# A change to a kernel

A Trainium2 kernel in raw Bass. Each change is traced through the code before it is run; then its result is given, and at the end why.

## The inputs

From the reference program:

~~~python
D_MODEL = 1024
BATCH = 1
SEQ = 512
DEPTH = 1
NORM_EPS = 1e-6
NEG_INF = -1e30
TOP_BONUS = 1e9
NUM_BUCKETS = 32
T5_MAX_DISTANCE = 128
NSA_HEADS = 8
NSA_KV_GROUPS = 2
NSA_HEAD_DIM = 64
CMP_LEN = 32
CMP_STRIDE = 16
SEL_BLOCK = 64
SEL_TOPK = 16
WINDOW = 512
NSA_Q_BLOCK = 128
NSA_WIDTH = NSA_HEADS * NSA_HEAD_DIM
NSA_KV_WIDTH = NSA_KV_GROUPS * NSA_HEAD_DIM
N_NSA_BRANCH = 3
GLA_HEADS = 4
GLA_KEY_DIM = 64
GLA_VAL_DIM = 128
GLA_GATE_RANK = 16
GLA_GATE_TAU = 16.0
GLA_CHUNK = 64
MOBA_HEADS = 8
MOBA_HEAD_DIM = 64
MOBA_BLOCK = 256
MOBA_TOPK = 3
MOBA_Q_BLOCK = 32
MOBA_WIDTH = MOBA_HEADS * MOBA_HEAD_DIM
N_BRANCHES = 3
FFN_HIDDEN = ((8 * D_MODEL + 3 * 256 - 1) // (3 * 256)) * 256
D_IN = sum(SPLIT_SIZES)
kernel_name = 'hybrid_nsa_gla_moba_block'
_drawn_inputs = setup_inputs
def setup_inputs(seed: int = 0) -> dict:
    key = jax.random.key(seed)
    ks = jax.random.split(key, 22)
    L, dk = DEPTH, NSA_HEAD_DIM
    def nrm(k, shape, scale):
        return jax.random.normal(k, shape, jnp.float32) * scale
    return {
        'x': nrm(ks[0], (BATCH, SEQ, D_MODEL), 1.0),
        'rel_bias': nrm(ks[1], (NUM_BUCKETS, NSA_HEADS + MOBA_HEADS), 0.2),
        'norm_mix_pre': 1.0 + nrm(ks[2], (L, D_MODEL), 0.02),
        'norm_mix_post': 1.0 + nrm(ks[3], (L, D_MODEL), 0.02),
        'norm_ffn_pre': 1.0 + nrm(ks[4], (L, D_MODEL), 0.02),
        'norm_ffn_post': 1.0 + nrm(ks[5], (L, D_MODEL), 0.02),
        'w_in': nrm(ks[6], (L, D_MODEL, D_IN), D_MODEL ** -0.5),
        'nsa_pe_k': nrm(ks[7], (L, CMP_LEN, dk), 0.1),
        'nsa_pe_v': nrm(ks[8], (L, CMP_LEN, dk), 0.1),
        'nsa_cmp_k_w1': nrm(ks[9], (L, CMP_LEN * dk, dk), (CMP_LEN * dk) ** -0.5),
        'nsa_cmp_k_w2': nrm(ks[10], (L, dk, dk), dk ** -0.5),
        'nsa_cmp_v_w1': nrm(ks[11], (L, CMP_LEN * dk, dk), (CMP_LEN * dk) ** -0.5),
        'nsa_cmp_v_w2': nrm(ks[12], (L, dk, dk), dk ** -0.5),
        'gla_gate_w2': nrm(ks[13], (L, GLA_GATE_RANK, GLA_HEADS * GLA_KEY_DIM), GLA_GATE_RANK ** -0.5),
        'gla_gate_b': nrm(ks[14], (L, GLA_HEADS * GLA_KEY_DIM), 0.1),
        'gla_norm': 1.0 + nrm(ks[15], (L, GLA_VAL_DIM), 0.02),
        'w_branch_a': nrm(ks[16], (L, NSA_WIDTH, D_MODEL), NSA_WIDTH ** -0.5),
        'w_branch_b': nrm(ks[17], (L, GLA_HEADS * GLA_VAL_DIM, D_MODEL), (GLA_HEADS * GLA_VAL_DIM) ** -0.5),
        'w_branch_c': nrm(ks[18], (L, MOBA_WIDTH, D_MODEL), MOBA_WIDTH ** -0.5),
        'w_out': nrm(ks[19], (L, D_MODEL, D_MODEL), D_MODEL ** -0.5),
        'w_ffn_in': nrm(ks[20], (L, D_MODEL, 2 * FFN_HIDDEN), D_MODEL ** -0.5),
        'w_ffn_out': nrm(ks[21], (L, FFN_HIDDEN, D_MODEL), FFN_HIDDEN ** -0.5),
    }
def setup_inputs(seed=0):
    import zlib
    import numpy as np
    out = dict(_drawn_inputs(seed))
    spreads = {}
    factors = {'norm_mix_post': 3.635,
     'norm_ffn_pre': 3.462,
     'norm_ffn_post': 16.234,
     'nsa_pe_k': 34.768,
     'gla_norm': 3.809,
     'rel_bias': 2.716,
     'nsa_pe_v': 4.48}
    for name, (base, spread) in spreads.items():
        noise = np.random.default_rng([zlib.crc32(name.encode()), seed]).standard_normal(out[name].shape)
        drawn = base * np.exp(spread * noise) if base else spread * noise
        out[name] = jnp.asarray(drawn.astype(out[name].dtype))
    for name, factor in factors.items():
        out[name] = (out[name] * factor).astype(out[name].dtype)
    return out
~~~

## The kernel

This version passes the check below. Parts that the changes do not touch are left out, as marked.

~~~python
from contextlib import ExitStack
import numpy as np
import concourse.bass as bass
from concourse import mybir
F32 = mybir.dt.float32
F32R = mybir.dt.float32r
BF16 = mybir.dt.bfloat16
U16 = mybir.dt.uint16
U8 = mybir.dt.uint8
ALU = mybir.AluOpType
ACT = mybir.ActivationFunctionType
AX = mybir.AxisListType
P = 128
SEQ, D = 512, 1024
NT = SEQ // P
KD = D // P
HID = 2816
NF = HID // P
EPS = 1e-6
MASKED = -1e30
CHUNK = 1024
RAW_SLOTS, SPLIT_SLOTS = 4, 2
A_Q, A_KC, A_VC, A_KS, A_VS, A_KW, A_VW, A_G = 0, 512, 640, 768, 896, 1024, 1152, 1280
B_Q, B_K, B_V, B_R, B_LR = 1304, 1560, 1816, 2328, 2840
# ... lines 25 to 34 left out
C_OUT = C_BR + N_GATES // 2
C_FIN = C_OUT + 8
C_FOUT = C_FIN + 2 * NF
# ... lines 38 to 80 left out
def program(nc, wpack, small_d, rows_d, mask_d, x_d, out_d):
    ctx = ExitStack()
    with ctx:
        def sem(name):
            return ctx.enter_context(nc.semaphore(name))
        bank = [ctx.enter_context(nc.psum_tensor(f"bank{i}", [P, 512], F32)) for i in range(8)]
# ... lines 87 to 91 left out
        wh = at(48, "w_hi", [P, SPLIT_SLOTS, CHUNK], F32R)
        wl = at(56, "w_lo", [P, SPLIT_SLOTS, CHUNK], F32R)
# ... lines 94 to 98 left out
        stat = at(69.5, "stat", [P, 96])
        minus_half = at(69.875, "minus_half", [P, 4])
        gsq = at(70, "gsq", [P, 512])
        headones = stat[:, 80:82]
# ... lines 103 to 118 left out
        xs = at(112, "xs", [P, NT, D])
# ... lines 120 to 156 left out
        xr = at(88, "xr", [P, NT, D])
        wpost = at(104, "wpost", [P, D])
        wfpre = at(108, "wfpre", [P, D])
        x1 = at(128, "x1", [P, NT, D])
        xn = at(144, "xn", [P, 2, D])
        junk = at(152, "junk", [P, 512])
        junk_x = at(154, "junk_x", [P, D])
        wfpost = at(160, "wfpost", [P, D])
        extra = {}
        for name, first, kib in (("out", C_OUT + 4, 72), ("gate0", C_FIN, 168), ("gate1", C_FIN + 2, 184)):
# ... lines 167 to 170 left out
        act = at(72, "act", [P, NF, SEQ])
        ash = at(116, "as_hi", [P, 2, SEQ], F32R)
        asl = at(120, "as_lo", [P, 2, SEQ], F32R)
        silu = at(124, "silu", [P, 2, SEQ])
        small_in, mask_in = sem("small_in"), sem("mask_in")
        x_in = [sem(f"x_in{t}") for t in range(NT)]
        xr_in, posts_in, wfpost_in, stored = sem("xr_in"), sem("posts_in"), sem("wfpost_in"), sem("stored")
# ... lines 178 to 180 left out
        w_used = sem("w_used")
# ... lines 182 to 208 left out
        bias_far, s_full, s_max, s_exp = sem("bias_far"), sem("s_full"), sem("s_max"), sem("s_exp")
        s_rcp, s_prob, t_full, pv_done = sem("s_rcp"), sem("s_prob"), sem("t_full"), sem("pv_done")
        t_hi, t_lo = sem("t_hi"), sem("t_lo")
        head_part, head_sum = sem("head_part"), sem("head_sum")
        head_hi, head_lo = sem("head_hi"), sem("head_lo")
        gl_copied, p_full = sem("gl_copied"), sem("p_full")
# ... lines 215 to 220 stand in the diff
        f_sig, f_free, a_hi, a_lo = sem("f_sig"), sem("f_free"), sem("a_hi"), sem("a_lo")
        z_full, z_sq, z_ms, z_rstd, out_ready = (sem("z_full"), sem("z_sq"), sem("z_ms"), sem("z_rstd"),
                                                 sem("out_ready"))
        block = ctx.enter_context(nc.Block())
        def landed(eng, slot, turn):
            eng.wait_ge(w_in[slot], 16 * (turn + 1))
# ... lines 227 to 231 left out
        def split_weights(c):
            return extra.get(c) or (wh[:, c % SPLIT_SLOTS, :], wl[:, c % SPLIT_SLOTS, :])
        def slot_free(eng, c):
            if c in (C_OUT + 4, C_OUT + 5, C_FIN, C_FIN + 1):
                eng.wait_ge(pv_done, len(UNITS))
            elif c in (C_FIN + 2, C_FIN + 3):
                eng.wait_ge(d_ml, KD)
            elif c in (C_OUT + 6, C_OUT + 7):
                eng.wait_ge(w_used, c - 3)
            elif c in (C_FIN + 4, C_FIN + 5):
                eng.wait_ge(w_used, C_OUT + 8)
            else:
                eng.wait_ge(w_used, c - SPLIT_SLOTS + 1)
        def single_out(eng, c):
            eng.wait_ge(s_free[SINGLE[c] % 2], SINGLE[c] // 2 + 1)
        def tile_done(eng, c, group, t):
            if t < NT - 1:
                eng.wait_ge(tm_done, 3 * group + t + 1)
            else:
                eng.wait_ge(w_used, c + 1)
        def y_part_done(eng, t, half):
            if 2 * t + half < 2 * NT - 1:
                eng.wait_ge(y_full, 2 * t + half + 1)
            else:
                eng.wait_ge(w_used, C_OUT + 8)
# ... lines 257 to 321 left out
        def attention_act(sa, hi):
            sa.wait_ge(near_out, 16)
            for u in range(STEPS):
# ... lines 325 to 349 left out
                if u % 4 == 1 and 0 <= u // 4 - 1 < N_GATES:
                    f = u // 4 - 1
                    sa.wait_ge(w_used, C_GATE + f + 1)
# ... lines 353 to 355 left out
                    hi(C_GATE + f + 2)
        def transposed_lo(ve, t):
            for half in range(2):
                ve.wait_ge(n_hi, 2 * t + half + 1)
                ve.tensor_tensor(hl[:, 4 * half:4 * half + 4, P * t:P * t + P],
                                 bank[4 * half + t][:, :].rearrange("p (k c) -> p k c", k=4),
                                 hh[:, 4 * half:4 * half + 4, P * t:P * t + P].bitcast(F32),
                                 ALU.subtract).then_inc(n_lo, 1)
        def compressed_scores(ve, link):
            aux_out(ve, "cbias")
            by_head = cmpb[:, :, :].rearrange("p q (a r) -> p (q a) r", a=2)
            for t in range(NT):
# ... lines 368 to 370 left out
                link(ve.tensor_tensor(mine, both[:, :, 0, :], by_head[:, :, 24 - 8 * t:56 - 8 * t], ALU.add))
                ve.tensor_tensor(mine, mine, both[:, :, 1, :], ALU.add).then_inc(tm_free[t], 1)
# ... lines 373 to 386 left out
            ve.tensor_tensor(pcs[:, :, :], pcs[:, :, :], cst[:, 3, :].unsqueeze(2).broadcast_to([P, 32, 32]),
                             ALU.mult).then_inc(cs_prob, 1)
        def attention_dve(ve, link, lo):
            ve.wait_ge(ob_out, 32)
            ve.wait_ge(near_out, 16)
            for u in range(STEPS):
                if u < len(UNITS):
# ... lines 394 to 401 left out
                    ve.tensor_tensor_reduce(probs(u), score_bank(u)[:, 0:n], fullb[:, k % 2, 512 - n:512],
                                            -1.0, 3e38, ALU.add, ALU.min, stat_of(u, 0)).then_inc(s_max, 1)
# ... lines 404 to 407 left out
                if u % 4 == 0 and 0 <= H < len(PASSES):
# ... lines 409 to 415 left out
                    else:
                        g = 3 * head_column(n) + (1 if br == "s" else 2)
                        link(ve.reciprocal(mine[:, 3, :], mine[:, 1, :]))
                        ve.tensor_tensor(mine[:, 2, :], mine[:, 3, :], gate[:, :, g], ALU.mult).then_inc(s_rcp, 1)
# ... lines 420 to 428 left out
                if n is not None:
                    part = head_rows(n)[0]
                    ve.wait_ge(head_part, n + 1)
                    ve.tensor_tensor(part, output_bank(n)[0:64, :], part, ALU.add).then_inc(head_sum, 1)
# ... lines 433 to 455 left out
        def attention_pe(te, mm, three):
# ... lines 457 to 462 left out
            for u in range(STEPS):
                if u < len(UNITS):
                    br, n, i = UNITS[u]
                    cols, m = slice(P * i, P * i + P), P * (i + 1)
# ... lines 467 to 471 left out
                    mm(score_bank(u)[:, 0:m], query(n)[:, cols], k2[:, 0:m], start=True, stop=False)
                    mm(score_bank(u)[:, 0:m], query(n)[:, cols], k1[:, 0:m], start=False, stop=True).then_inc(s_full, 1)
# ... lines 474 to 501 left out
                if u < len(UNITS):
# ... lines 503 to 509 left out
                    for k in (2 * r, 2 * r + 1):
                        last = three(gate_bank(f)[:, :], wh[:, c % 2, k * P:k * P + P], wl[:, c % 2, k * P:k * P + P],
                                     hh[:, k, :], hl[:, k, :], k == 0, k == KD - 1)
                    if r == UNITS_PER_GATE - 1:
                        last.then_inc(w_used, 1)
        @block.sync
        def _(sp):
# ... lines 517 to 593 left out
            sp.dma_start(xr[:, :, :], x_d.rearrange("(t p) d -> p t d", p=P)).then_inc(xr_in, 16)
            sp.dma_start(wpost[:, :], rows_d[0, :, :]).then_inc(posts_in, 16)
# ... lines 596 to 604 left out
            for c in range(C_OUT + RAW_SLOTS, C_FIN + 4 + RAW_SLOTS):
                fetch(c)
            first = C_FIN + 4 + RAW_SLOTS
            with sp.Fori(0, (N_CHUNKS - first) // RAW_SLOTS) as i:
                for j in range(RAW_SLOTS):
                    c = first + j
                    sp.wait_ge(w_lo_dve, i * RAW_SLOTS + (c - RAW_SLOTS + 1 - C_MERGE))
                    sp.dma_start(raw[:, c % RAW_SLOTS, :],
                                 wpack[bass.ds(i * RAW_SLOTS + c, 1), :, :].rearrange("o p n -> (o p) n")
                                 ).then_inc(w_in[c % RAW_SLOTS], 16)
            for c in range(first + (N_CHUNKS - first) // RAW_SLOTS * RAW_SLOTS, N_CHUNKS):
# ... lines 616 to 624 stand in the diff
            pool.memset(tri[:, :], 1.0 / 16).then_inc(zeros_ready, 1)
            pool.memset(minus_half[:, :], -0.5).then_inc(zeros_ready, 1)
            pool.memset(flip[:, :], 0.0).then_inc(zeros_ready, 1)
            pool.wait_ge(zeros_ready, 4)
            pool.affine_select(out=ident[:, :], in_=ident[:, :], compare_op=ALU.not_equal, fill=1.0, base=0,
                               pattern=[[-1, P]], channel_multiplier=1).then_inc(const_ready, 1)
# ... lines 631 to 637 left out
            for t in range(NT):
                pool.wait_ge(ms_ready, t + 1)
                pool.tensor_tensor(stat[:, 4 + t:5 + t], stat[:, t:t + 1], minus_half[:, 0:1], ALU.pow).then_inc(rstd_ready, 1)
            def lo(c):
                s, b = c % RAW_SLOTS, c % SPLIT_SLOTS
                n = WIDTH.get(STRAIGHT[c][0], CHUNK)
                landed(pool, s, c // RAW_SLOTS)
                pool.wait_ge(w_hi, c + 1)
                pool.tensor_tensor(wl[:, b, 0:n], raw[:, s, 0:n], wh[:, b, 0:n].bitcast(F32),
                                   ALU.subtract).then_inc(w_lo_pool, 1)
            def scale(u):
                n = P * (UNITS[u][2] + 1)
                pool.wait_ge(s_rcp, u // 4 + 1)
                pool.tensor_tensor(probs(u), probs(u), stat_of(u, 2).broadcast_to([P, n]), ALU.mult).then_inc(s_prob, 1)
# ... lines 652 to 655 left out
            lo(0)
            lo(1)
            for c in range(C_MERGE):
                if c + 2 < C_MERGE:
                    lo(c + 2)
# ... lines 661 to 663 left out
                if 0 <= k < NT:
                    pool.wait_ge(o_ms, k + 1)
                    pool.tensor_tensor(stat[:, 32 + 4 * k:36 + 4 * k], stat[:, 16 + 4 * k:20 + 4 * k],
# ... lines 667 to 675 left out
            def y_power(t):
                pool.wait_ge(y_ms, t + 1)
                pool.tensor_tensor(stat[:, 8 + t:9 + t], stat[:, 4 + t:5 + t], minus_half[:, 0:1],
                                   ALU.pow).then_inc(y_rstd, 1)
            def x_power(t):
                pool.wait_ge(x_ms, t + 1)
                pool.tensor_tensor(stat[:, 24 + t:25 + t], stat[:, 20 + t:21 + t], minus_half[:, 0:1],
# ... lines 683 to 686 left out
            for t in range(NT):
                pool.wait_ge(z_ms, t + 1)
                pool.tensor_tensor(stat[:, 40 + t:41 + t], stat[:, 36 + t:37 + t], minus_half[:, 0:1],
                                   ALU.pow).then_inc(z_rstd, 1)
        @block.scalar
        def _(sa):
            sa.dma_start(lmask[:, :, :], mask_d[:, :, :]).then_inc(mask_in, 16)
            def hi(c):
                s = c % RAW_SLOTS
                n = WIDTH.get(STRAIGHT[c][0], CHUNK) if c < C_MERGE else CHUNK
                landed(sa, s, c // RAW_SLOTS)
                if c >= SPLIT_SLOTS:
                    slot_free(sa, c)
                sa.activation(split_weights(c)[0][:, 0:n], raw[:, s, 0:n], ACT.Copy).then_inc(w_hi, 1)
            for i, t in enumerate((1, 3)):
                sa.wait_ge(x_in[t], 16)
                sa.activation(gr[:, 2 * i:2 * i + 2, :].rearrange("p a b -> p (a b)"), xs[:, t, :], ACT.Square,
                              accum_out=stat[:, 12 + t:13 + t]).then_inc(sq_act, 1)
            hi(0)
            sa.wait_ge(small_in, 16)
            for k in range(KD):
# ... lines 708 to 710 left out
                if k == 1:
                    hi(1)
# ... lines 713 to 715 left out
            for c in range(C_MERGE):
                kind, j = STRAIGHT[c]
                hi(c + 2)
                ps = single_bank(c) if c in SINGLE else None
                done = s_free[SINGLE[c] % 2] if c in SINGLE else None
                if c in SINGLE:
                    sa.wait_ge(w_used, c + 1)
# ... lines 723 to 743 left out
                elif kind == "br" and j == 3:
                    for t in range(NT):
                        tile_done(sa, c, 1, t)
                        sa.activation(gr[:, t, :], bank[t][:, :], ACT.Silu).then_inc(tm_free[t], 1)
# ... lines 748 to 809 left out
            attention_act(sa, hi)
            for s in range(N_GATES):
# ... lines 812 to 816 left out
                if s % 2 == 0 and s > 0:
                    hi(C_BR + s // 2 + 1)
# ... lines 819 to 821 left out
            for m in range(1, 8):
                hi(C_OUT + m)
            hi(C_FIN)
            hi(C_FIN + 1)
            def y_squares(t, half):
                y_part_done(sa, t, half)
                if 2 * t + half > 0:
                    sa.wait_ge(y_sq, 2 * t + half)
                sa.activation(junk[:, :], bank[4 * (1 - half) + t][:, :], ACT.Square,
                              accum_out=stat[:, 48 + 2 * t + half:49 + 2 * t + half]).then_inc(y_sq, 1)
            def x_squares(t):
                if t > 0:
                    sa.wait_ge(x_sq, t)
                sa.wait_ge(x1_ready, t + 1)
                sa.activation(junk_x[:, :], x1[:, t, :], ACT.Square,
                              accum_out=stat[:, 28 + t:29 + t]).then_inc(x_sq, 1)
            y_squares(0, 0)
            hi(C_FIN + 2)
            y_squares(0, 1)
            hi(C_FIN + 3)
            y_squares(1, 0)
            x_squares(0)
            y_squares(1, 1)
            y_squares(2, 0)
            x_squares(1)
            transposed_hi(sa, 0)
            y_squares(2, 1)
            y_squares(3, 0)
# ... lines 850 to 867 stand in the diff
                        if part == 1:
                            sa.wait_ge(w_used, i * 4 + C_FIN + 2 * f + 1)
                            sa.wait_ge(f_free, i * 2 + f + 1)
                            sa.activation(silu[:, f - 2, :], bank[2 * f - 4][:, :], ACT.Silu).then_inc(f_sig, 1)
                        sa.wait_ge(w_in[c % RAW_SLOTS], i * 16 + 16 * (c // RAW_SLOTS + 1))
                        sa.wait_ge(w_used, i * 4 + c - SPLIT_SLOTS + 1)
                        sa.activation(wh[:, c % 2, :], raw[:, c % RAW_SLOTS, :], ACT.Copy).then_inc(w_hi, 1)
            def act_hi(k):
                sa.wait_ge(f_free, k + 3)
# ... lines 877 to 886 stand in the diff
                    sa.wait_ge(w_used, i * 4 + c - 1)
                    sa.activation(ash[:, k % 2, :], act[:, bass.ds(i * 4 + k, 1), :].rearrange("p o n -> p (o n)"),
                                  ACT.Copy).then_inc(a_hi, 1)
                    sa.wait_ge(w_in[c % RAW_SLOTS], i * 16 + 16 * (c // RAW_SLOTS + 1))
                    sa.activation(wh[:, c % 2, :], raw[:, c % RAW_SLOTS, :], ACT.Copy).then_inc(w_hi, 1)
            for k in range(20, NF):
# ... lines 893 to 904 stand in the diff
            def link(ins):
                chain[0] += 1
                ins.then_inc(dchain, 1)
                ve.wait_ge(dchain, chain[0])
            def x_sum(t):
                ve.wait_ge(x_in[t], 16)
                link(ve.tensor_tensor_reduce(gv[:, t:t + 2, :].rearrange("p a b -> p (a b)"), xs[:, t, :],
                                             xs[:, t, :], 1.0, 0.0, ALU.mult, ALU.add, stat[:, 12 + t:13 + t]))
            def x_average(t):
                if t % 2:
                    ve.wait_ge(sq_act, t // 2 + 1)
                ve.tensor_scalar(stat[:, t:t + 1], stat[:, 12 + t:13 + t], 1.0 / D, EPS, ALU.mult,
                                 ALU.add).then_inc(ms_ready, 1)
            def x_scale(t):
                ve.wait_ge(rstd_ready, t + 1)
                ve.tensor_scalar(xs[:, t, :], xs[:, t, :], stat[:, 4 + t:5 + t], None, ALU.mult).then_inc(xn_ready, 1)
# ... lines 921 to 931 left out
            for k in range(KD):
                ve.wait_ge(h_hi, k + 1)
                ve.scalar_tensor_tensor(out=hl[:, k, :], in0=input_bank(k)[:, :], scalar=small[:, S_PRE + k:S_PRE + k + 1],
                                        in1=hh[:, k, :].bitcast(F32), op0=ALU.mult,
                                        op1=ALU.subtract).then_inc(h_lo, 1)
            def lo(c):
                high, low = split_weights(c)
                ve.wait_ge(w_hi, c + 1)
                ve.tensor_tensor(low, raw[:, c % RAW_SLOTS, :], high.bitcast(F32), ALU.subtract).then_inc(w_lo_dve, 1)
# ... lines 941 to 969 left out
            def gla_mul(l):
# ... lines 971 to 978 left out
                ve.tensor_tensor(z[:, :, 0, :], z[:, :, 0, :], level_view(gk[:, :], s)[:, :, 0, :],
                                 ALU.mult).then_inc(z_ready, 1)
                for odd in range(2):
                    rows = slice(64 * odd, 64 * odd + 64)
                    later = "p (g n u s) -> p g n u s"
                    ve.tensor_tensor(qblock[rows, l % 2, :, odd, :].rearrange("p g (n s) -> p g n s", s=s),
                                     zz[rows, l % 2, :].rearrange(later, g=8, u=2, s=s)[:, :, :, 1, :],
                                     gq[rows, :].rearrange(later, g=8, u=2, s=s)[:, :, :, 1, :],
                                     ALU.mult).then_inc(z_ready, 1)
# ... lines 988 to 1009 left out
            for c in range(C_MERGE):
# ... lines 1011 to 1013 left out
                if kind == "agl":
                    aux_full(ve, "gates")
                    g2 = gate[:, :, :].rearrange("p t g -> p (t g)")
                    ve.tensor_scalar(g2, aux_bank("gates")[:, 0:96], 1.0, None, ALU.add).then_inc(aux_free[0], 1)
                    aux_out(ve, "gates")
                    ve.reciprocal(g2, g2).then_inc(gate_ready, 1)
                elif kind in ("kc", "vc"):
                    kv = 0 if kind == "kc" else 1
                    ve.wait_ge(w_used, c + 1)
# ... lines 1023 to 1026 left out
                    for odd, g in KX_PARTS:
                        dst, src = kx_part(kxl, ps, kv, odd, g)
                        ins = ve.tensor_tensor(dst, src, kx_part(kxh, ps, kv, odd, g)[0].bitcast(F32), ALU.subtract)
                    ins.then_inc(done, 1)
                elif kind in ("w1k", "w1v"):
                    kv = 0 if kind == "w1k" else 1
                    ve.wait_ge(w_used, c + 1)
                    link(ve.tensor_copy(ghid[:, 4, kv:kv + 1], ps[0:64, 64:65]))
                    ve.tensor_scalar(ghid[:, 0, 64 * kv:64 * kv + 64], ps[0:64, 0:64], ghid[:, 4, kv:kv + 1], None,
                                     ALU.add).then_inc(done, 1)
                elif kind in ("ks", "kw", "aq", "cq", "ck"):
                    order = [x for x in STRAIGHT if x[0] in ("ks", "kw", "aq", "cq", "ck")]
                    first, second, factor = stacked(kind, j)
                    for half, (hi_, lo_, of) in enumerate((first, second)):
                        ve.wait_ge(s_hi, 8 + 2 * order.index((kind, j)) + half + 1)
                        ins = ve.scalar_tensor_tensor(out=lo_, in0=of(ps), scalar=factor, in1=hi_.bitcast(F32),
                                                      op0=ALU.mult, op1=ALU.subtract)
                    ins.then_inc(done, 1)
# ... lines 1045 to 1054 left out
                if c == 2:
                    for k in range(2):
                        aux_full(ve, f"z{k}")
                        ve.tensor_tensor(gz[:, 512 * k:512 * k + 512].rearrange("p (t n) -> p t n", t=2),
                                         aux_bank(f"z{k}")[:, :].rearrange("p (t n) -> p t n", t=2),
                                         small[:, S_GB:S_GB + 256].unsqueeze(1).broadcast_to([P, 2, 256]),
                                         ALU.add).then_inc(aux_free[AUX_AT[f"z{k}"] % 2], 1)
# ... lines 1062 to 1071 left out
                if c == 12:
                    ve.tensor_tensor(gz[:, :], gq[:, :], gk[:, :], ALU.mult).then_inc(qk_ready, 1)
                    gla_pick(6)
                    for odd in range(2):
                        link(ve.memset(headones[:, odd:odd + 1], 0.0))
                        ve.memset(headones[64 * odd:64 * odd + 64, odd:odd + 1], 1.0).then_inc(qk_ready, 1)
                    link(ve.memset(state[:, :, :], 0.0))
                if c == 13:
# ... lines 1080 to 1084 left out
                    ve.tensor_tensor(zz[:, 0, :], zz[:, 0, :], gk[:, :], ALU.mult).then_inc(kd_ready, 1)
                    ve.tensor_tensor(zz[:, 1, :], zz[:, 1, :], gq[:, :], ALU.mult).then_inc(kd_ready, 1)
                if 15 <= c < 19:
                    t = c - 15
                    if t < 3:
                        aux_full(ve, f"s{t}")
                        ps_s = aux_bank(f"s{t}")[:, :].rearrange("p (a n) -> p a n", a=2)
                        own = [(slice(64 * odd, 64 * odd + 64), p, slice(P * odd, P * odd + P))
# ... lines 1093 to 1095 left out
                        for rows, p, cols in own:
                            if t == 0:
                                ins = ve.tensor_copy(state[rows, p, cols], ps_s[rows, p, cols])
                            else:
                                ins = ve.scalar_tensor_tensor(out=state[rows, p, cols], in0=state[rows, p, cols],
                                                              scalar=ebl[rows, 4 * p + t:4 * p + t + 1],
                                                              in1=ps_s[rows, p, cols], op0=ALU.mult, op1=ALU.add)
                            if (rows.start, p) == (64, 1):
                                ins.then_inc(aux_free[AUX_AT[f"s{t}"] % 2], 1)
                            else:
                                link(ins)
                    ve.wait_ge(o_sq, t + 1)
                    link(ve.tensor_reduce(stat[:, 64 + 4 * t:68 + 4 * t],
                                          gsq[:, :].rearrange("p (h c) -> p h c", h=4), AX.X, ALU.add))
                    ve.tensor_scalar(stat[:, 16 + 4 * t:20 + 4 * t], stat[:, 64 + 4 * t:68 + 4 * t], 1.0 / 128, EPS,
                                     ALU.mult, ALU.add).then_inc(o_ms, 1)
# ... lines 1112 to 1114 left out
                    for h in range(4):
                        ins = ve.scalar_tensor_tensor(out=gr[:, t, P * h:P * h + P], in0=ps_o[:, P * h:P * h + P],
                                                      scalar=stat[:, 32 + 4 * t + h:33 + 4 * t + h],
                                                      in1=gr[:, t, P * h:P * h + P], op0=ALU.mult, op1=ALU.mult)
                    ins.then_inc(aux_free[AUX_AT[f"o{t}"] % 2], 1)
                if c == 19:
                    for t in range(NT):
                        ve.wait_ge(ot_hi, t + 1)
                        ve.scalar_tensor_tensor(out=obl[:, :, P * t:P * t + P],
                                                in0=bank[t][:, :].rearrange("p (h c) -> p h c", h=4),
                                                scalar=small[:, S_GNORM:S_GNORM + 1],
                                                in1=obh[:, :, P * t:P * t + P].bitcast(F32), op0=ALU.mult,
# ... lines 1127 to 1129 left out
                    link(ve.tensor_tensor(ghid[:, 1, :], ghid[:, 0, :], ghid[:, 0, :], ALU.mult))
                    link(ve.tensor_scalar(ghid[:, 1, :], ghid[:, 1, :], GELU_3, GELU_1, ALU.mult, ALU.add))
                    link(ve.tensor_tensor(ghid[:, 2, :], ghid[:, 1, :], ghid[:, 0, :], ALU.mult))
                    ve.tensor_scalar(ghid[:, 2, :], ghid[:, 2, :], -80.0, None, ALU.max).then_inc(hid_u, 1)
                    ve.wait_ge(hid_e, 1)
                    link(ve.tensor_scalar(ghid[:, 3, :], ghid[:, 3, :], 1.0, None, ALU.add))
                    link(ve.reciprocal(ghid[:, 3, :], ghid[:, 3, :]))
                    ve.tensor_tensor(ghid[:, 5, :], ghid[:, 3, :], ghid[:, 0, :], ALU.mult).then_inc(hid_ready, 1)
                if c == 20:
                    aux_full(ve, "cmp")
                    ps_c = aux_bank("cmp")
                    link(ve.tensor_copy(ckc[0:64, 0, :], ps_c[0:64, 0:64]))
# ... lines 1142 to 1149 left out
                if c == FIRST_MOBA:
                    compressed_scores(ve, link)
                if c + 2 >= C_MERGE:
                    lo(c + 2)
# ... lines 1154 to 1156 left out
            attention_dve(ve, link, lo)
            for s in range(N_GATES):
                n, b = divmod(s, 3)
                m = mrg[:, n % 2, :]
                if s % 2 == 0 and s > 0:
                    lo(C_BR + s // 2 + 1)
# ... lines 1163 to 1165 left out
                else:
                    ve.wait_ge(w_used, C_BR + s // 2 + 1)
# ... lines 1168 to 1171 left out
                ve.tensor_tensor(m if b == 0 else prod[:, :], sig[:, s % 2, :], bank[s % 4][:, :],
                                 ALU.mult).then_inc(d_free, 1)
                if b > 0:
                    ve.wait_ge(d_free, s + 3)
                    ve.tensor_tensor(m, m, prod[:, :], ALU.add).then_inc(d_acc, 1)
# ... lines 1177 to 1179 left out
            for m in range(1, 10):
                lo(C_OUT + m)
            def y_mean(t):
                ve.wait_ge(y_sq, 2 * t + 2)
                link(ve.tensor_tensor(stat[:, t:t + 1], stat[:, 48 + 2 * t:49 + 2 * t],
                                      stat[:, 49 + 2 * t:50 + 2 * t], ALU.add))
                ve.tensor_scalar(stat[:, 4 + t:5 + t], stat[:, t:t + 1], 1.0 / D, EPS, ALU.mult,
# ... lines 1187 to 1201 stand in the diff
                                 ALU.add).then_inc(x_ms, 1)
            def normalised(t):
                ve.wait_ge(x_rstd, t + 1)
# ... lines 1205 to 1227 stand in the diff
            ve.engine_nop().then_inc(f_free, 2)
            for f in range(2):
# ... lines 1230 to 1236 stand in the diff
                        ve.wait_ge(w_hi, i * 4 + c + 1)
                        ve.tensor_tensor(wl[:, c % 2, :], raw[:, c % RAW_SLOTS, :], wh[:, c % 2, :].bitcast(F32),
                                         ALU.subtract).then_inc(w_lo_dve, 1)
                        if part == 0:
                            ve.wait_ge(f_sig, i * 2 + f + 1)
                            ve.wait_ge(w_used, i * 4 + C_FIN + 2 * f + 2)
                            ve.tensor_tensor(act[:, bass.ds(i * 2 + f, 1), :].rearrange("p o n -> p (o n)"),
                                             silu[:, f - 2, :], bank[2 * f - 3][:, :], ALU.mult).then_inc(f_free, 1)
            def act_lo(k):
# ... lines 1246 to 1255 stand in the diff
                    ve.wait_ge(a_hi, i * 4 + k + 1)
                    ve.tensor_tensor(asl[:, k % 2, :], act[:, bass.ds(i * 4 + k, 1), :].rearrange("p o n -> p (o n)"),
                                     ash[:, k % 2, :].bitcast(F32), ALU.subtract).then_inc(a_lo, 1)
                    ve.wait_ge(w_hi, i * 4 + c + 1)
                    ve.tensor_tensor(wl[:, c % 2, :], raw[:, c % RAW_SLOTS, :], wh[:, c % 2, :].bitcast(F32),
                                     ALU.subtract).then_inc(w_lo_dve, 1)
            for k in range(20, NF):
                act_lo(k)
                lo(C_FOUT + k)
            def z_mean(t):
                ve.wait_ge(z_sq, 2 * t + 2)
                link(ve.tensor_tensor(stat[:, t:t + 1], stat[:, 56 + 2 * t:57 + 2 * t],
# ... lines 1268 to 1285 stand in the diff
            def three(out, lh, ll, rh, rl, start, stop):
                mm(out, ll, rh, start=start, stop=False, skip_group_check=True)
                mm(out, lh, rl, start=False, stop=False, skip_group_check=True)
                return mm(out, lh, rh, start=False, stop=stop, skip_group_check=True)
            def feature_major(out, b, nk=KD, xh=hh, xl=hl, at_=0):
                for k in range(nk):
                    cols = slice(at_ + k * P, at_ + k * P + P)
                    last = three(out, wh[:, b, cols], wl[:, b, cols], xh[:, k, :], xl[:, k, :],
# ... lines 1294 to 1296 left out
            for t in range(NT):
                te.wait_ge(xn_ready, t + 1)
                for k in range(KD):
                    ins = te.transpose(input_bank(k)[:, t * P:t * P + P], xs[:, t, k * P:k * P + P], ident[:, :])
                    if t == NT - 1:
                        ins.then_inc(xT_full, 1)
# ... lines 1303 to 1327 left out
            def token_major(c):
# ... lines 1329 to 1331 left out
                for t in range(NT):
# ... lines 1333 to 1335 left out
                    for k in range(nk):
                        cols = slice(k * width, k * width + width)
                        last = three(bank[t][:, 0:width], hh[:, nk * j + k, t * P:t * P + P],
                                     hl[:, nk * j + k, t * P:t * P + P], wh[:, b, cols], wl[:, b, cols],
# ... lines 1340 to 1343 left out
            def chunk(c):
# ... lines 1345 to 1352 left out
                if kind == "agl":
                    for k in range(KD):
                        te.wait_ge(h_lo, k + 1)
                        last = three(single_bank(c)[0:64, :], wh[:, b, 64 * k:64 * k + 64],
                                     wl[:, b, 64 * k:64 * k + 64], hh[:, k, :], hl[:, k, :], k == 0, k == KD - 1)
                elif kind in ("bv", "br", "nv", "cv"):
                    last = token_major(c)
                elif kind in ("w1k", "w1v"):
                    kv = 0 if kind == "w1k" else 1
                    single_out(te, slot_of("kc" if kv == 0 else "vc"))
                    for k in range(16):
                        cols = slice(k // 8, k // 8 + 66)
                        last = three(single_bank(c)[0:64, 0:66], wh[:, b, 64 * k:64 * k + 64],
                                     wl[:, b, 64 * k:64 * k + 64], kxh[:, kv, k % 8, cols], kxl[:, kv, k % 8, cols],
# ... lines 1367 to 1369 left out
                last.then_inc(w_used, 1)
# ... lines 1371 to 1462 left out
            attention_pe(te, mm, three)
            branch = [(oa[:, :, 0, :], oa[:, :, 1, :]), (ob2[:, 0, :, :], ob2[:, 1, :, :]),
                      (oc[:, :, 0, :], oc[:, :, 1, :])]
            for s in range(N_GATES):
# ... lines 1467 to 1478 left out
                feature_major(bank[s % 4][:, :], c % 2, nk=4, xh=xh, xl=xl,
                              at_=512 * part).then_inc(p_full if part == 0 else w_used, 1)
            def out_part(m, t):
                q, half = OUT_ORDER[m]
                high, low = split_weights(C_OUT + m)
                for k in range(2):
                    kk = 2 * q + k
                    cols = slice(512 * k, 512 * k + 512)
                    last = three(bank[4 * (1 - half) + t][:, :], meh[:, kk, t * P:t * P + P],
                                 mel[:, kk, t * P:t * P + P], high[:, cols], low[:, cols],
                                 q == 0 and k == 0, q == 3 and k == 1)
                return last
            def normalised_transposes(t):
                te.wait_ge(n_ready, t + 1)
                for half in range(2):
                    for k in range(4):
                        last = te.transpose(bank[4 * half + t][:, k * P:k * P + P],
                                            xn[:, t % 2, (4 * half + k) * P:(4 * half + k) * P + P], ident[:, :])
                    last.then_inc(n_T, 1)
            def up_half(c, out, tokens):
# ... lines 1499 to 1501 left out
                for k in range(KD):
                    cols = slice(k * P, k * P + P)
                    last = three(out[:, tokens], high[:, cols], low[:, cols], hh[:, k, tokens], hl[:, k, tokens],
                                 k == 0, k == KD - 1)
                return last
            for m in range(4):
# ... lines 1508 to 1514 left out
                last.then_inc(w_used, 1)
            te.wait_ge(d_ml, KD)
            for t in range(NT):
                for half, parts in enumerate(((6, 4), (5, 7))):
# ... lines 1519 to 1525 left out
                    else:
                        last.then_inc(w_used, 4)
# ... lines 1528 to 1530 left out
            early, late = slice(0, 256), slice(256, 512)
            up_half(C_FIN, bank[0], early)
            up_half(C_FIN + 1, bank[1], early)
            normalised_transposes(2)
            up_half(C_FIN + 2, bank[4], early)
            normalised_transposes(3)
            up_half(C_FIN + 3, bank[5], early)
            te.wait_ge(n_lo, 8)
            for k, b in enumerate((0, 1, 4, 5)):
                up_half(C_FIN + k, bank[b], late).then_inc(w_used, 1)
            with te.Fori(0, NF // 2 - 1) as i:
                for f in range(2, 4):
                    te.wait_ge(f_free, i * 2 + f + 1)
                    for part in range(2):
                        c = C_FIN + 2 * f + part
# ... lines 1546 to 1567 stand in the diff
                    te.wait_ge(w_hi, i * 4 + C_FOUT + k + 1)
                    te.wait_ge(w_lo_dve, i * 4 + C_FOUT + k + 1 - C_MERGE)
                    te.wait_ge(a_hi, i * 4 + k + 1)
                    te.wait_ge(a_lo, i * 4 + k + 1)
                    for t in range(NT):
                        last = down(k, t, False, False)
                    last.then_inc(w_used, 1)
            for k in range(18, 20):
                te.wait_ge(w_hi, C_FOUT + k + 1)
                lo_split(te, C_FOUT + k)
                te.wait_ge(a_hi, k + 1)
                te.wait_ge(a_lo, k + 1)
                for t in range(NT):
                    last = down(k, t, False, False)
                last.then_inc(w_used, 1)
            te.wait_ge(w_hi, N_CHUNKS)
            lo_split(te, N_CHUNKS - 1)
# ... lines 1585 to 1592 stand in the diff
    return np.ascontiguousarray(np.stack(masks, 1).astype(np.uint16))
def pack_weights(a):
    w, out = a["w_in"][0], []
    packed = np.zeros((N_CHUNKS, P, CHUNK), np.float32)
    def tiles(m):
        k, n = m.shape
        return m.reshape(k // P, P, n).transpose(1, 0, 2).reshape(P, k // P * n)
    cols = {"bq": (B_Q, P), "bk": (B_K, P), "kc": (A_KC, P), "vc": (A_VC, P), "ks": (A_KS, P), "kw": (A_KW, P),
            "cq": (C_Q, P), "ck": (C_K, P), }
    for kind, j in STRAIGHT:
        if kind == "agl":
            gap = np.zeros((D, 16), np.float32)
            out.append(tiles(np.concatenate([w[:, B_LR:B_LR + 16], gap, w[:, A_G:A_G + 24], gap[:, :8]], 1)))
        elif kind in cols:
            at, n = cols[kind]
# ... lines 1608 to 1619 left out
    for n in range(KD):
        for b in range(3):
            out.append(tiles(w[:, M_G + D * b + P * n:M_G + D * b + P * n + P]))
# ... lines 1623 to 1631 left out
    for q, half in OUT_ORDER:
        out.append(tiles(a["w_out"][0][256 * q:256 * q + 256, 512 * half:512 * half + 512]))
    for f in range(NF):
        for side in range(2):
            out.append(tiles(a["w_ffn_in"][0][:, HID * side + P * f:HID * side + P * f + P]))
    for k in range(NF):
# ... lines 1638 to 1656 left out
def kernel(**inputs):
# ... lines 1658 to 1660 left out
    rows = np.stack([np.broadcast_to(a[n][0], (P, D)) for n in
# ... lines 1662 to 1668 left out
    args.append(nc.dram_tensor("x_out", (1, SEQ, D), F32, kind="ExternalOutput").ap())
    program(nc, *args)
    return run_bass_kernel_spmd(nc, [arrays], core_ids=[0]).results[0]["x_out"]
~~~

## The check

Each version is built for the chip and then run in the instruction-level simulator with its race detector on. The run must end, and the outputs must be finite and agree with the reference within bounds. A version can fail by a data race, a semaphore race, a deadlock, NaN or inf, wrong values, a read of memory that it has not written, or a refusal by the build. The simulator fills memory that was never written with NaN and refuses most reads of bytes that still belong to an earlier tile.

## Change 1, to the kernel above

~~~diff
--- before.py
+++ after.py
@@ -215,6 +215,7 @@
         gl_stored = [sem("gl_stored0"), sem("gl_stored1")]
         gl_read = [sem(f"gl_read{i}") for i in range(4)]
         d_sig, d_free, d_acc, d_mh, d_ml = sem("d_sig"), sem("d_free"), sem("d_acc"), sem("d_mh"), sem("d_ml")
+        y_weighted, z_weighted = sem("y_weighted"), sem("z_weighted")
         y_full, y_sq, y_ms, y_rstd, x1_ready = sem("y_full"), sem("y_sq"), sem("y_ms"), sem("y_rstd"), sem("x1_ready")
         x_sq, x_ms, x_rstd, n_ready, n_T = sem("x_sq"), sem("x_ms"), sem("x_rstd"), sem("n_ready"), sem("n_T")
         n_hi, n_lo = sem("n_hi"), sem("n_lo")
@@ -616,9 +617,10 @@
                 fetch(c)
             sp.dma_start(wfpost[:, :], rows_d[2, :, :]).then_inc(wfpost_in, 16)
             for t in range(NT):
+                cols = slice(0, D) if t < NT - 1 else slice(0, 512)
                 sp.wait_ge(out_ready, t + 1)
-                sp.dma_start(out_d[0, t * P:(t + 1) * P, :], x1[:, t, :]).then_inc(stored, 16)
-            sp.wait_ge(stored, 16 * NT)
+                sp.dma_start(out_d[0, t * P:(t + 1) * P, cols], x1[:, t, cols]).then_inc(stored, 16)
+            sp.wait_ge(stored, 16 * (NT + 1))
         @block.gpsimd
         def _(pool):
             pool.memset(ident[:, :], 0.0).then_inc(zeros_ready, 1)
@@ -850,18 +852,18 @@
             transposed_hi(sa, 1)
             x_squares(2)
             y_squares(3, 1)
+            x_squares(3)
             hi(C_FIN + 4)
-            x_squares(3)
-            hi(C_FIN + 5)
             transposed_hi(sa, 2)
             transposed_hi(sa, 3)
+            hi(C_FIN + 5)
             def silu_of(f):
                 sa.wait_ge(w_used, C_FIN + 2 * f + 1)
                 sa.wait_ge(f_free, f + 1)
                 sa.activation(silu[:, f, :], bank[4 * f][:, :], ACT.Silu).then_inc(f_sig, 1)
             silu_of(0)
             silu_of(1)
-            with sa.Fori(0, NF // 2 - 1) as i:
+            with sa.Fori(0, NF // 2 - 2) as i:
                 for f in range(2, 4):
                     for part in range(2):
                         c = C_FIN + 2 * f + 2 + part
@@ -877,10 +879,16 @@
                 if k >= 2:
                     sa.wait_ge(w_used, C_FOUT + k - 1)
                 sa.activation(ash[:, k % 2, :], act[:, k, :], ACT.Copy).then_inc(a_hi, 1)
-            for k in range(4):
+            for f in range(NF - 2, NF):
+                hi(C_FIN + 2 * f + 2)
+                act_hi(f - NF + 2)
+                sa.wait_ge(w_used, C_FIN + 2 * f + 1)
+                sa.wait_ge(f_free, f + 1)
+                sa.activation(silu[:, f % 2, :], bank[2 * (f % 2)][:, :], ACT.Silu).then_inc(f_sig, 1)
+                hi(C_FIN + 2 * f + 3)
+            for k in range(2, 4):
                 act_hi(k)
-                if k >= 2:
-                    hi(C_FOUT + k)
+                hi(C_FOUT + k)
             with sa.Fori(0, 4) as i:
                 for k in range(4, 8):
                     c = C_FOUT + k
@@ -893,12 +901,14 @@
                 act_hi(k)
                 hi(C_FOUT + k)
             for t in range(NT):
-                sa.wait_ge(z_full, t + 1)
                 for half in range(2):
+                    sa.wait_ge(z_full, 2 * t + half + 1)
                     if t + half > 0:
                         sa.wait_ge(z_sq, 2 * t + half)
                     sa.activation(junk[:, :], bank[4 * half + t][:, :], ACT.Square,
                                   accum_out=stat[:, 56 + 2 * t + half:57 + 2 * t + half]).then_inc(z_sq, 1)
+            sa.wait_ge(out_ready, NT + 1)
+            sa.dma_start(out_d[0, (NT - 1) * P:NT * P, 512:1024], x1[:, NT - 1, 512:1024]).then_inc(stored, 16)
         @block.vector
         def _(ve):
             chain = [0]
@@ -1187,15 +1197,15 @@
                                  ALU.add).then_inc(y_ms, 1)
             ve.wait_ge(xr_in, 16)
             ve.wait_ge(posts_in, 32)
+            def weighted(t, half):
+                ve.wait_ge(y_sq, 2 * t + half + 1)
+                cols = slice(512 * half, 512 * half + 512)
+                ve.tensor_tensor(x1[:, t, cols], bank[4 * (1 - half) + t][:, :], wpost[:, cols], ALU.mult).then_inc(y_weighted, 1)
             def residual(t):
                 ve.wait_ge(y_rstd, t + 1)
-                for half in range(2):
-                    ins = ve.scalar_tensor_tensor(out=x1[:, t, 512 * half:512 * half + 512],
-                                                  in0=bank[4 * (1 - half) + t][:, :], scalar=stat[:, 8 + t:9 + t],
-                                                  in1=wpost[:, 512 * half:512 * half + 512], op0=ALU.mult,
-                                                  op1=ALU.mult)
-                link(ins)
-                ve.tensor_tensor(x1[:, t, :], x1[:, t, :], xr[:, t, :], ALU.add).then_inc(x1_ready, 1)
+                ve.wait_ge(y_weighted, 2 * t + 2)
+                ve.scalar_tensor_tensor(out=x1[:, t, :], in0=x1[:, t, :], scalar=stat[:, 8 + t:9 + t],
+                                        in1=xr[:, t, :], op0=ALU.mult, op1=ALU.add).then_inc(x1_ready, 1)
             def x_mean(t):
                 ve.wait_ge(x_sq, t + 1)
                 ve.tensor_scalar(stat[:, 20 + t:21 + t], stat[:, 28 + t:29 + t], 1.0 / D, EPS, ALU.mult,
@@ -1205,23 +1215,20 @@
                 ve.wait_ge(x1_ready, t + 1)
                 ve.scalar_tensor_tensor(out=xn[:, t % 2, :], in0=x1[:, t, :], scalar=stat[:, 24 + t:25 + t],
                                         in1=wfpre[:, :], op0=ALU.mult, op1=ALU.mult).then_inc(n_ready, 1)
-            for t in range(2):
+            weighted(0, 0)
+            for t in range(NT):
                 y_mean(t)
+                weighted(t, 1)
                 residual(t)
-                lo(C_FIN + 2 + t)
+                if t < 2:
+                    lo(C_FIN + 2 + t)
+                else:
+                    transposed_lo(ve, t - 2)
                 x_mean(t)
+                if t + 1 < NT:
+                    weighted(t + 1, 0)
                 normalised(t)
-            transposed_lo(ve, 0)
-            y_mean(2)
-            residual(2)
-            transposed_lo(ve, 1)
-            x_mean(2)
-            normalised(2)
-            y_mean(3)
-            residual(3)
             lo(C_FIN + 4)
-            x_mean(3)
-            normalised(3)
             transposed_lo(ve, 2)
             transposed_lo(ve, 3)
             lo(C_FIN + 5)
@@ -1230,7 +1237,7 @@
                 ve.wait_ge(f_sig, f + 1)
                 ve.wait_ge(w_used, C_FIN + 2 * f + 2)
                 ve.tensor_tensor(act[:, f, :], silu[:, f, :], bank[4 * f + 1][:, :], ALU.mult).then_inc(f_free, 1)
-            with ve.Fori(0, NF // 2 - 1) as i:
+            with ve.Fori(0, NF // 2 - 2) as i:
                 for f in range(2, 4):
                     for part in range(2):
                         c = C_FIN + 2 * f + 2 + part
@@ -1246,10 +1253,16 @@
                 ve.wait_ge(a_hi, k + 1)
                 ve.tensor_tensor(asl[:, k % 2, :], act[:, k, :], ash[:, k % 2, :].bitcast(F32),
                                  ALU.subtract).then_inc(a_lo, 1)
-            for k in range(4):
+            for f in range(NF - 2, NF):
+                lo(C_FIN + 2 * f + 2)
+                act_lo(f - NF + 2)
+                ve.wait_ge(f_sig, f + 1)
+                ve.wait_ge(w_used, C_FIN + 2 * f + 2)
+                ve.tensor_tensor(act[:, f, :], silu[:, f % 2, :], bank[2 * (f % 2) + 1][:, :], ALU.mult).then_inc(f_free, 1)
+                lo(C_FIN + 2 * f + 3)
+            for k in range(2, 4):
                 act_lo(k)
-                if k >= 2:
-                    lo(C_FOUT + k)
+                lo(C_FOUT + k)
             with ve.Fori(0, 4) as i:
                 for k in range(4, 8):
                     c = C_FOUT + k
@@ -1268,18 +1281,28 @@
                                       stat[:, 57 + 2 * t:58 + 2 * t], ALU.add))
                 ve.tensor_scalar(stat[:, 36 + t:37 + t], stat[:, t:t + 1], 1.0 / D, EPS, ALU.mult,
                                  ALU.add).then_inc(z_ms, 1)
+            def z_weight(t, half):
+                ve.wait_ge(z_sq, 2 * t + half + 1)
+                cols = slice(512 * half, 512 * half + 512)
+                ve.tensor_tensor(xn[:, t % 2, cols], bank[4 * half + t][:, :], wfpost[:, cols], ALU.mult).then_inc(z_weighted, 1)
+            def z_out(t, cols):
+                ve.wait_ge(z_rstd, t + 1)
+                ve.wait_ge(z_weighted, 2 * t + 2)
+                ve.scalar_tensor_tensor(out=x1[:, t, cols], in0=xn[:, t % 2, cols], scalar=stat[:, 40 + t:41 + t],
+                                        in1=x1[:, t, cols], op0=ALU.mult, op1=ALU.add).then_inc(out_ready, 1)
             ve.wait_ge(wfpost_in, 16)
-            z_mean(0)
+            z_weight(0, 0)
             for t in range(NT):
-                ve.wait_ge(z_rstd, t + 1)
-                for half in range(2):
-                    link(ve.scalar_tensor_tensor(out=xn[:, t % 2, 512 * half:512 * half + 512],
-                                                 in0=bank[4 * half + t][:, :], scalar=stat[:, 40 + t:41 + t],
-                                                 in1=wfpost[:, 512 * half:512 * half + 512], op0=ALU.mult,
-                                                 op1=ALU.mult))
-                if t + 1 < NT:
-                    z_mean(t + 1)
-                ve.tensor_tensor(x1[:, t, :], x1[:, t, :], xn[:, t % 2, :], ALU.add).then_inc(out_ready, 1)
+                z_mean(t)
+                z_weight(t, 1)
+                if t < NT - 1:
+                    if t >= 1:
+                        ve.wait_ge(out_ready, t)
+                    z_weight(t + 1, 0)
+                    z_out(t, slice(0, D))
+                else:
+                    z_out(t, slice(0, 512))
+                    z_out(t, slice(512, D))
         @block.tensor
         def _(te):
             mm = nc.tensor.matmul
@@ -1546,22 +1569,28 @@
                         te.wait_ge(w_hi, i * 4 + c + 1)
                         te.wait_ge(w_lo_dve, i * 4 + c + 1 - C_MERGE)
                         feature_major(bank[2 * f + part - 4][:, :], c % 2).then_inc(w_used, 1)
+            def down_half(k, t, half, start, stop):
+                b, bw = k % 2, (C_FOUT + k) % 2
+                cols = slice(512 * half, 512 * half + 512)
+                return three(bank[4 * half + t][:, :], ash[:, b, t * P:t * P + P], asl[:, b, t * P:t * P + P],
+                             wh[:, bw, cols], wl[:, bw, cols], start, stop)
             def down(k, t, start, stop):
-                b, bw = k % 2, (C_FOUT + k) % 2
-                for half in range(2):
-                    cols = slice(512 * half, 512 * half + 512)
-                    last = three(bank[4 * half + t][:, :], ash[:, b, t * P:t * P + P], asl[:, b, t * P:t * P + P],
-                                 wh[:, bw, cols], wl[:, bw, cols], start, stop)
-                return last
+                down_half(k, t, 0, start, stop)
+                return down_half(k, t, 1, start, stop)
             for k in range(2):
                 te.wait_ge(w_hi, C_FOUT + k + 1)
                 lo_split(te, C_FOUT + k)
                 te.wait_ge(a_hi, k + 1)
                 te.wait_ge(a_lo, k + 1)
                 if k == 0:
+                    for t in range(NT):
+                        down_half(k, t, 1, True, False)
                     te.wait_ge(f_free, NF + 2)
-                for t in range(NT):
-                    last = down(k, t, k == 0, False)
+                    for t in range(NT):
+                        last = down_half(k, t, 0, True, False)
+                else:
+                    for t in range(NT):
+                        last = down(k, t, False, False)
                 last.then_inc(w_used, 1)
             with te.Fori(0, 4) as i:
                 for k in range(2, 6):
@@ -1585,8 +1614,9 @@
             te.wait_ge(a_hi, NF)
             te.wait_ge(a_lo, NF)
             for t in range(NT):
-                down(NF - 2, t, False, False)
-                down(NF - 1, t, False, True).then_inc(z_full, 1)
+                for half in range(2):
+                    down_half(NF - 2, t, half, False, False)
+                    down_half(NF - 1, t, half, False, True).then_inc(z_full, 1)
 def level_masks():
     j, i = np.arange(P)[:, None], np.arange(P)[None, :]
     masks = [(i // (2 * s) == j // (2 * s)) & (j // s % 2 == 0) & (i // s % 2 == 1) for s in LEVELS] + [i == j]
~~~

### Trace

1. Hunks, in order.
 - New semaphores `y_weighted`, `z_weighted`.
 - sync: the store of t=3 covers columns 0:512; the final wait on `stored` is 80.
 - scalar: `x_squares(3)` moves before `hi(C_FIN + 4)`, `hi(C_FIN + 5)` after the last transposes; the gate loop drops from 10 to 9 trips, with f=20,21 unrolled around `act_hi(0)` and `act_hi(1)`.
 - scalar tail: `z_full` is waited per half; a store of x1[3] columns 512:1024 is added.
 - vector: `weighted`/`residual` replace the old pair; one loop over t; 9 trips plus an unrolled f=20,21; `z_weight`/`z_out` replace the tail.
 - tensor: `down_half`; at k=0 the banks 4-7 go before the `f_free` wait; `z_full` counts 8.

2. Stores. `out_ready` gets one increment for each of t=0,1,2 and two for t=3, so 5. Sync waits 1,2,3,4; the fourth is `z_out(3, slice(0, 512))`, exactly the columns it stores. Scalar waits `NT + 1` = 5 and stores the other half. Can `stored` be met by a mix of increments? Five DMAs give 80 and the only wait asks for 80, so every increment must have arrived. DRAM ranges are disjoint, and the write of x1[3] columns 512: does not touch what sync reads.

3. Weighting. `weighted(t, half)` reads bank 4*(1-half)+t after `y_sq` ≥ 2t+half+1. Scalar raised that after reading the same bank, having itself waited for the tensor engine, so that bank has no second user. Scalar's next square is in another bank. `wpost` is covered by `posts_in` 32. Both operands are legal: one PSUM input, one SBUF input, fp32.

4. `y_weighted` sequence: (0,0)=1, (0,1)=2, (1,0)=3, (1,1)=4, ..., (3,1)=8. `residual(t)` waits 2t+2: 2, 4, 6, 8, so the read-after-write on x1 is covered. The semaphore has one incrementing engine with a strict FIFO queue. The result is rstd·(y·wpost)+xr, the former arithmetic in another order. `normalised` still waits `x1_ready`.

5. Does writing x1[t] half a tile earlier hit live data? x1 sits at 128 to 144 KiB. The earlier allocations there are in lines left out. In the version before, x1[0], x1[1] and x1[2] were written while the tensor engine still had t=3 output parts to do, so operands those parts share could not lie there. Only x1[3]'s first half (140 to 142) is newly written before the last part finishes; no printed line puts anything there.

6. Cross-engine order in the y phase, traced for deadlock.
 - t=0: vector needs `y_sq` 2, then `y_rstd` 1. Scalar's `hi(C_FIN + 2)` and `hi(C_FIN + 3)` precede `y_squares(1,0)`. `x_squares(0)` needs `x1_ready` 1, already given. `weighted(1, 0)` needs `y_sq` 3, raised before `x_squares(0)`.
 - t=1: `y_sq` 4 comes after `x_squares(0)`; `x_squares(1)` follows `y_squares(2,0)`, which needs only the tensor engine; `weighted(2, 0)` needs 5, that one.
 - t=2: `y_sq` 6 comes after `transposed_hi(sa, 0)`, which needs `n_ready` 1, given at t=0. `transposed_lo(ve, 0)` follows. Scalar then passes `transposed_hi(sa, 1)` on `n_ready` 2 and does `x_squares(2)`. `weighted(3, 0)` needs 7, already raised.
 - t=3: `y_sq` 8, `transposed_lo(ve, 1)`, then `x_squares(3)`, which now directly follows `y_squares(3,1)`.
 No cycle appears. `hi(C_FIN + 4)` and `hi(C_FIN + 5)` wait `w_used` C_OUT+8, which no later step feeds.

7. Is xn reused too soon? `normalised(2)` overwrites xn[0], read by transposes(0). `transposed_lo(ve, 0)` waits `n_hi` 2 just before it, and `n_hi` follows the transposes. `normalised(3)` has `transposed_lo(ve, 1)` in front.
 Before up_half uses banks 0, 1, 4 and 5 there may be waits in lines left out; `n_lo` reaches 4 in the t=3 pass, without needing `up_half`.

8. Gate loop counts. Nine scalar trips convert C_FIN+6 to C_FIN+41. The unrolled part adds +42, +43, then +44 = C_FOUT and +45 = C_FOUT+1. Old total: ten trips to +45. `hi(c)` waits `c - 1` through `slot_free`, as the loop did; `landed` counts also agree. The first trip uses f=2,3 and the middle trip i=4 uses f=10,11. For f=20 the bank is 0 and silu[0]; for f=21 bank 2 and silu[1]; vector takes banks 1 and 3. The tensor loop, still ten trips, writes bank[2*f+part-4], the same four.

9. `act_hi(0)` waits `f_free` 3: two from `engine_nop` plus act[0]. `act_hi(1)` waits 4. ash[0], ash[1] at 116 have no reader yet. `act_lo` waits `a_hi`. Progress: chunk C_FIN+42 at the tensor engine needs `f_free` 22, the product of f=19 from the ninth trip. Chunk +43's conversion needs +41 used; the product of f=20 needs `w_used` C_FIN+42, satisfied by +41. For f=21: silu waits `w_used` C_FIN+43 and `f_free` 22, and vector waits C_FIN+44. Conversion of C_FOUT needs C_FIN+43. Each value is reached by an earlier instruction.

10. Early down projection. Before `f_free` 24, banks 4-7 are written with start. Banks 4 and 5 were last read for f=1, whose product gives `f_free` 4; the tensor loop waited 4 at f=3. Banks 6 and 7 were last read by the transposed copies, closed by `te.wait_ge(n_lo, 8)`. Banks 0-3 wait for 24. Each bank gets one start, and `first_mm` clears only its bank. The last half-0 matmul carries `w_used`; matmuls complete in order, so weight slot and ash reuse remain guarded.

11. Tail. `z_full` is 2t+half+1 up to 8; scalar squares then raise `z_sq`. `z_weight` waits the same count. `z_weighted` order gives (t,1) = 2t+2, matching `z_out`. Is xn[0] safe at `z_weight(2, 0)`? It runs in t=1 after `ve.wait_ge(out_ready, 1)`, so `z_out(0)` is finished. `z_weight(3, 0)` waits 2, closing `z_out(1)`. `z_weight(0, 0)` touches xn[0] after transposes(2), covered by `n_hi`. `z_mean` links its sum before scaling, and `z_rstd` comes from Pool.
 act overlaps xr and wpost from f=8; those reads were waited through `x1_ready` and `y_weighted` before the loop.

12. Weighing. No fault survives in printed lines. The riskiest new access is the early write of banks 4-7, closed by the tensor engine's earlier `f_free` 4 and `n_lo` 8 waits; next is xn reuse, closed by `ve.wait_ge(out_ready, t)`. The residual doubt is what 140 to 142 KiB held. The forecast is a pass.

Verdict before the run: it passes the check (chance of passing: 88 in 100).

### Result

The version passed the check.

## Why change 1 passed

A near version failed with a data race:

~~~text
PsumBankConflict: PSUM bank conflict (core 0): DVE READ(bank4) and the earlier Activation READ(bank4) both use PSUM bank 4, partitions 0-31, and nothing orders them: the earlier instruction is Activation instruction #465 and engine DVE is only synchronized with Activation instructions through #464.
Prior Instruction I-2225 : ACT Activation wait:S[y_full]>=1 out=[dt.float32@junk_121_set:[[512, 128], [1, 512]], dt.float32@stat_59_set+48:[[96, 128], [1, 1]]] in=[dt.float32@bank4_set:[[512, 128], [1, 512]], 0, 1, 0] func=ActivationFunctionType.Square  update:S[y_sq]++1
[cut]
~~~

From that version to this one:

~~~diff
--- before.py
+++ after.py
@@ -1199,5 +1199,5 @@
             ve.wait_ge(posts_in, 32)
             def weighted(t, half):
-                y_part_done(ve, t, half)
+                ve.wait_ge(y_sq, 2 * t + half + 1)
                 cols = slice(512 * half, 512 * half + 512)
                 ve.tensor_tensor(x1[:, t, cols], bank[4 * (1 - half) + t][:, :], wpost[:, cols], ALU.mult).then_inc(y_weighted, 1)
@@ -1218,6 +1218,6 @@
             weighted(0, 0)
             for t in range(NT):
+                y_mean(t)
                 weighted(t, 1)
-                y_mean(t)
                 residual(t)
                 if t < 2:
@@ -1283,5 +1283,5 @@
                                  ALU.add).then_inc(z_ms, 1)
             def z_weight(t, half):
-                ve.wait_ge(z_full, 2 * t + half + 1)
+                ve.wait_ge(z_sq, 2 * t + half + 1)
                 cols = slice(512 * half, 512 * half + 512)
                 ve.tensor_tensor(xn[:, t % 2, cols], bank[4 * half + t][:, :], wfpost[:, cols], ALU.mult).then_inc(z_weighted, 1)
@@ -1294,6 +1294,6 @@
             z_weight(0, 0)
             for t in range(NT):
+                z_mean(t)
                 z_weight(t, 1)
-                z_mean(t)
                 if t < NT - 1:
                     if t >= 1:
~~~

The change splits out `weighted(t, half)`, which reads `bank[4 * (1 - half) + t]`. Scalar's `y_squares(t, half)` reads the same bank. Both are reads, but the Trainium skill's PSUM page says two engines on one bank and quadrant collide, reads against reads included. The deciding line is `ve.wait_ge(y_sq, 2 * t + half + 1)`: Scalar raises `y_sq` on the Square itself, so DVE starts after that read is finished.

The near version had `y_part_done(ve, t, half)` there. That wait orders DVE after the tensor engine only. Scalar waits on the same point, `wait:S[y_full]>=1`, so both were released together. The message names exactly this pair: the Square reading bank4 that updates `S[y_sq]`, and a DVE read of bank4, likely `weighted(0, 0)`, where 4 * (1 - 0) + 0 = 4.

The tail had the same shape: `z_weight` waited on `z_full`, as Scalar's squares do. It now waits on `z_sq`. That tail collision was not run, since the first conflict stopped the check.

In the kernel before the change, `residual` waited on `y_rstd`, which follows `y_ms` and `y_mean`'s `ve.wait_ge(y_sq, 2 * t + 2)`, so both squares were already done.

On a chip. No chip run of this version is shown, and a pass in the simulator leaves that open.

The trace in hindsight. The forecast was right. Step 3 decided it: `y_sq` at 2t+half+1 is raised after Scalar has read the same bank, so the bank "has no second user"; step 11 gives the matching `z_sq` count. Step 12 ranked the early writes of banks 4-7 above this shared read, though both are closed by printed waits. Step 5 rested on left-out lines: the earlier holders of 128 to 144 KiB and the place of the first transposes are not printed. Step 7 left possible waits before `up_half` open in the same way. The pass settles both doubts for the simulator only.

To carry over. When a change lets a second engine read a PSUM bank as soon as the matmul is done, check that it waits for the other reader's completion semaphore and not only for the producer's, because two reads of one bank and quadrant also collide.
